# A change to a kernel

A Trainium2 kernel in raw Bass. Each change is traced through the code before it is run; then its result is given, and at the end why.

## The inputs

From the reference program:

~~~python
D_MODEL = 1024
BATCH = 1
SEQ = 1024
DEPTH = 2
N_A_LAYERS = DEPTH // 2
N_B_LAYERS = DEPTH - N_A_LAYERS
M_HEADS = 4
M_V_DIM = D_MODEL // M_HEADS
M_QK_DIM = M_V_DIM // 2
M_CHUNK = 128
GATE_CAP = 15.0
M_IN_DIM = 2 * M_HEADS * M_QK_DIM + 2 * D_MODEL + 2 * M_HEADS
A_HEADS = 16
A_KV_HEADS = 4
A_GROUP = A_HEADS // A_KV_HEADS
A_HEAD_DIM = 64
WINDOW = 128
ROPE_DIM = A_HEAD_DIM // 4
ROPE_THETA = 500000.0
D_FF = 4 * D_MODEL
DEEPNORM_ALPHA = (2 * DEPTH) ** 0.25
DEEPNORM_BETA = (8 * DEPTH) ** -0.25
LN_EPS = 1e-5
RMS_EPS = 1e-6
N_MOD = 6
kernel_name = "yoco_mlstm_swa_sink_hybrid"
F32 = jnp.float32
_drawn_inputs = setup_inputs
def setup_inputs(seed: int = 0) -> dict:
    key = jax.random.key(seed)
    ks = jax.random.split(key, 24)
    nrm = jax.random.normal
    D = D_MODEL
    kv_dim = A_KV_HEADS * A_HEAD_DIM
    x = nrm(ks[0], (BATCH, SEQ, D), F32)
    c = nrm(ks[1], (BATCH, D), F32)
    offsets = jax.random.randint(ks[2], (BATCH, 1), 0, 1024, dtype=jnp.int32)
    positions = offsets + jnp.arange(SEQ, dtype=jnp.int32)[None, :]
    ada_w = nrm(ks[3], (DEPTH, D, N_MOD * D), F32) * (0.1 * D ** -0.5)
    ada_b = nrm(ks[4], (DEPTH, N_MOD * D), F32) * 0.01
    kv_ada_w = nrm(ks[5], (D, 2 * D), F32) * (0.1 * D ** -0.5)
    kv_ada_b = nrm(ks[6], (2 * D,), F32) * 0.01
    a_w_in = nrm(ks[7], (N_A_LAYERS, D, M_IN_DIM), F32) * D ** -0.5
    b_i = nrm(ks[8], (N_A_LAYERS, M_HEADS), F32) * 0.01
    b_f = jnp.linspace(3.0, 6.0, M_HEADS, dtype=F32)[None, :] + nrm(ks[9], (N_A_LAYERS, M_HEADS), F32) * 0.01
    a_b_gates = jnp.concatenate([b_i, b_f], axis=-1)
    a_norm_w = 1.0 + 0.02 * nrm(ks[10], (N_A_LAYERS, D), F32)
    a_w_out = nrm(ks[11], (N_A_LAYERS, D, D), F32) * (D ** -0.5 * DEEPNORM_BETA)
    w_k = nrm(ks[12], (D, kv_dim), F32) * D ** -0.5
    w_v = nrm(ks[13], (D, kv_dim), F32) * (D ** -0.5 * DEEPNORM_BETA)
    w_kv = jnp.concatenate([w_k, w_v], axis=-1)
    b_w_q = nrm(ks[14], (N_B_LAYERS, D, A_HEADS * A_HEAD_DIM), F32) * D ** -0.5
    b_sinks = nrm(ks[15], (N_B_LAYERS, A_HEADS), F32) * 0.5
    b_w_o = nrm(ks[16], (N_B_LAYERS, A_HEADS * A_HEAD_DIM, D), F32) * ((A_HEADS * A_HEAD_DIM) ** -0.5 * DEEPNORM_BETA)
    mlp_w_up = nrm(ks[17], (DEPTH, D, D_FF), F32) * D ** -0.5
    mlp_w_down = nrm(ks[18], (DEPTH, D_FF, D), F32) * (D_FF ** -0.5 * DEEPNORM_BETA)
    ln_g = 1.0 + 0.02 * nrm(ks[19], (2 * DEPTH, D), F32)
    ln_b = 0.02 * nrm(ks[20], (2 * DEPTH, D), F32)
    return {"x": x, "c": c, "positions": positions, "ada_w": ada_w, "ada_b": ada_b,
            "kv_ada_w": kv_ada_w, "kv_ada_b": kv_ada_b, "a_w_in": a_w_in, "a_b_gates": a_b_gates,
            "a_norm_w": a_norm_w, "a_w_out": a_w_out, "w_kv": w_kv, "b_w_q": b_w_q,
            "b_sinks": b_sinks, "b_w_o": b_w_o, "mlp_w_up": mlp_w_up, "mlp_w_down": mlp_w_down,
            "ln_g": ln_g, "ln_b": ln_b}
def setup_inputs(seed=0):
    import zlib
    import numpy as np
    out = dict(_drawn_inputs(seed))
    spreads = {}
    factors = {'ada_b': 4.497,
     'kv_ada_w': 4.989,
     'kv_ada_b': 30.505,
     'a_norm_w': 26.567,
     'b_sinks': 38.656}
    for name, (base, spread) in spreads.items():
        noise = np.random.default_rng([zlib.crc32(name.encode()), seed]).standard_normal(out[name].shape)
        drawn = base * np.exp(spread * noise) if base else spread * noise
        out[name] = __import__('jax').numpy.asarray(drawn.astype(out[name].dtype))
    for name, factor in factors.items():
        out[name] = (out[name] * factor).astype(out[name].dtype)
    return out
~~~

## The kernel

This version passes the check below. Parts that the changes do not touch are left out, as marked.

~~~python
import math
from contextlib import ExitStack
import numpy as np
import concourse.bass as bass
from concourse import mybir
F32 = mybir.dt.float32
F32R = mybir.dt.float32r
I32 = mybir.dt.int32
ALU = mybir.AluOpType
ACT = mybir.ActivationFunctionType
P = 128
S = 1024
D = 1024
DFF = 4 * D
T = S // P
K = D // P
HALF = 512
H = 4
DV = D // H
HC = H * T
# ... lines 21 to 23 left out
HD = 64
GROUP = 4
ROT = HD // 4
# ... lines 27 to 36 left out
SC_M0, SH_M0, G_M0, SH_F0, SC_F0, G_F0, SH_KV, SC_KV, SH_M1, SC_M1, G_M1, SH_F1, SC_F1, G_F1 = range(14)
NVEC = 14
# ... lines 39 to 46 left out
RING = 3
# ... lines 48 to 65 left out
    before = [x for x in range(w) if slot_of(x) == slot_of(w)]
# ... lines 67 to 73 left out
def load_order():
    out = []
    def ada(v, ks=range(K)):
# ... lines 77 to 109 left out
ORDER = load_order()
NUMBER = {x: n for n, x in enumerate(ORDER)}
LOADS_MLP0, LOADS_MLP1 = NUMBER["w", W_MLP0 + 4], NUMBER["w", W_MLP1 + 4]
N_LOADS = len(ORDER)
# ... lines 114 to 179 left out
def build(nc, stream, early, xt, x, consts, out):
    ctx = ExitStack()
    def sb(name, shape, dt=F32, where=ctx):
        return where.enter_context(nc.sbuf_tensor(name, shape, dt))
    def sem(name):
        return ctx.enter_context(nc.semaphore(name))
    with ctx:
# ... lines 187 to 194 left out
        stage = sb("stage", [P, 2, D])
        scratch = sb("scratch", [P, 2, HALF])
        acc = sb("acc", [P, D])
        mods = sb("mods", [P, NVEC, K])
        mulv = sb("mulv", [P, 5, K])
        addv = sb("addv", [P, 5, K])
        fcols = sb("fcols", [P, 7, K])
        ident = sb("ident", [P, P])
        ones = sb("ones", [P, 1])
        cs = sb("cs", [P, 2, K])
# ... lines 205 to 207 left out
        neghalf = sb("neghalf", [P, H])
# ... lines 209 to 213 left out
        gate_row = sb("gate_row", [P, H * (DV + 1)])
        with ExitStack() as a:
            negm = sb("negm", [HC, P], where=a)
            winter = sb("winter", [HC, P], where=a)
            cols = sb("cols", [P, 5, HC], where=a)
# ... lines 219 to 236 left out
        with ExitStack() as a:
            probst = sb("probst", [P, 2, HALF], where=a)
# ... lines 239 to 255 left out
        ps = ctx.enter_context(nc.psum_tensor("ps", [P, 8, HALF], F32))
        M = RING
        X = RING + 1
        rows_dram = nc.dram_tensor("rows_dram", (2, HC, P), F32, kind="Internal").ap()
        resid_dram = nc.dram_tensor("resid_dram", (T, P, D), F32, kind="Internal").ap()
# ... lines 261 to 266 stand in the diff
        loads_used = sem("loads_used")
        scaled = sem("scaled")
        hi_ready = sem("hi_ready")
        released = sem("released")
# ... lines 271 to 278 left out
        sum_done = sem("sum_done")
        sum_read = sem("sum_read")
# ... lines 281 to 345 left out
        def early_chunk(vec, k):
            return (early_place if vec else aux)[:, k * D:(k + 1) * D]
        class Steps:
            def __init__(self, eng, s):
                self.eng, self.sem, self.n = eng, s, 0
            def mark(self, ins):
                ins.then_inc(self.sem, 1)
                self.n += 1
                self.eng.wait_ge(self.sem, self.n)
        def wait_evac(eng, g, i=0, per=0):
# ... lines 356 to 359 left out
            eng.wait_ge(s, count[before] + 1 + per * i)
# ... lines 361 to 374 left out
        def loaded(eng, n, i=0, per=0):
            eng.wait_ge(stage_loaded[n % 2], 16 * (n // 2 + 1) + 8 * per * i)
        block = ctx.enter_context(nc.Block())
        @block.sync
        def _(sp):
            sp.dma_start(cs[:, 0, :], consts["c"]).then_inc(c_in, 16)
            for vec in range(2):
# ... lines 382 to 389 stand in the diff
                    sp.wait_ge(loads_used, 2 * i + (b - 1))
                    sp.dma_start(stage[:, b, :], stream[2 * i + b]).then_inc(stage_loaded[b], 16)
            for t in range(T):
                sp.wait_ge(final_ready, t + 1)
                sp.dma_start(out[t * P:(t + 1) * P, :], resid[:, t, 0:D]).then_inc(stored, 16)
            sp.wait_ge(stored, 16 * T)
# ... lines 396 to 401 stand in the diff
                pool.dma_start(rows_dram[w], src[:]).then_inc(rows_out, 16)
            pool.wait_ge(rows_out, 32)
            def chunk_rows(w, c, dst, landed):
                src = rows_dram[w].rearrange("(h t) n -> t h n", t=T)[c]
                pool.dma_start(dst, src.partition_broadcast(P)).then_inc(landed, 16)
# ... lines 407 to 418 left out
            for c in range(T):
# ... lines 420 to 422 left out
                pool.tensor_tensor(mean, mean, neghalf[:], ALU.pow).then_inc(rms_ready, 1)
# ... lines 424 to 463 left out
            for dst, src in ((lnrows[:, 1, :], "ln_g"), (acc[:], "ln_b")):
                pool.dma_start(dst, consts[src][1].partition_broadcast(P)).then_inc(rows_in, 16)
            pool.wait_ge(rows_in, 64)
            pool.tensor_scalar(lnrows[:, 1, :], lnrows[:, 1, :], ALPHA, None, ALU.mult)
            pool.tensor_scalar(acc[:], acc[:], ALPHA, None, ALU.mult).then_inc(rows_ready, 1)
# ... lines 469 to 495 left out
        def _(act):
            act.dma_start(mods[:], consts["mod_bias"]).then_inc(mod_bias_in, 16)
            for dst, name in ((ident[:], "ident"), (fcols[:], "fcols"),
                              (pair_sum[:], "pair_sum"), (gw[:], "gate_w")):
                act.dma_start(dst, consts[name]).then_inc(consts_in, 16)
            act.dma_start(gt[:, 0, :], consts["gate_b"].partition_broadcast(P)).then_inc(consts_in, 16)
            act.wait_ge(c_in, 16)
            act.activation(cs[:, 1, :], cs[:, 0, :], ACT.Exp, scale=-1.0).then_inc(gate_e, 1)
            def split(n, w, i=0, per=0):
                if is_scaled(w):
                    act.wait_ge(scaled, SCALED_BEFORE[n] + 1 + 4 * i)
                else:
                    loaded(act, n, i, per)
                former = former_in_slot(w)
                if former is not None:
                    if early_release(former):
                        act.wait_ge(released, early_release(former))
                    else:
                        act.wait_ge(group_done, groups_through(former) + 24 * i)
                act.activation(whi[:, slot_of(w), :], stage[:, n % 2, :], ACT.Copy).then_inc(hi_ready, 1)
# ... lines 516 to 524 stand in the diff
                act.wait_ge(u_made, k + 1)
                act.wait_ge(u_made_by_act, k + 1)
                act.activation(uhi[:, k, :], resid[:, k, 0:S], ACT.Copy).then_inc(u_hi, 1)
            act.wait_ge(consts_in, 80)
            act.activation(gws[:, :, 0:8], gw[:], ACT.Copy).then_inc(gate_e, 1)
            splits(2, 3)
# ... lines 531 to 539 left out
            splits(4, 5, 6)
            act.wait_ge(gate_m, 1)
            act.activation(scratch[0:16], ps[0:16, X:X + 2, :], ACT.Copy).then_inc(gate_e, 1)
# ... lines 543 to 549 left out
            splits(7)
            evac_qk(2)
            splits(8)
            evac_qk(3)
            splits(9)
            evac_qk(4)
            splits(10)
# ... lines 557 to 613 left out
            def make_u(event, t, mul, add):
                cut = slice(t * P, (t + 1) * P)
# ... lines 616 to 625 left out
            def make_gate_row(g):
                for half in range(2):
                    act.wait_ge(group_done, g + half + 1)
                    act.activation(gate_row[:, half * HALF:(half + 1) * HALF], ps[:, (g + half) % RING, :],
                                   ACT.Identity, bias=ones[:, 0:1]).then_inc(act_evac, 1)
# ... lines 631 to 658 left out
            def mlp_up(first, w0, load0, h0, i=0, per=0):
                for u in range(8):
                    f, half = UP[u]
                    cut = slice(half * HALF, (half + 1) * HALF)
                    act.wait_ge(group_done, first + u + 1 + 24 * i)
                    act.activation(h_whole[:, f, cut], ps[:, (first + u) % RING, :], ACT.Relu).then_inc(act_evac, 1)
                    act.wait_ge(relu_sq, h0 + u + 1 + 8 * i)
                    act.activation(hhi[:, f, cut], h_whole[:, f, cut], ACT.Copy).then_inc(h_hi, 1)
# ... lines 667 to 684 left out
            def evac_kt(t):
                act.wait_ge(kt_done, t + 1)
                act.activation(kt[:, :, t * P:(t + 1) * P],
                               ps[:, M, 0:2 * P].rearrange("p (m n) -> p m n", m=2), ACT.Copy).then_inc(kt_evac, 1)
# ... lines 689 to 704 left out
            def exps(n):
                p, r = n // 2, n % 2
                lo, small, dst = P if p % T == 0 else 0, att[:, p % 2], probs_of(n)
# ... lines 708 to 722 left out
            def out_hi(p):
# ... lines 724 to 727 left out
                act.activation(uhi[:, 4 * m:4 * m + 4, b * P:(b + 1) * P],
                               ps[:, X + 3, :].rearrange("p (k n) -> p k n", k=4), ACT.Copy).then_inc(at_hi, 1)
# ... lines 730 to 736 left out
            for p in range(PAIRS):
# ... lines 738 to 746 left out
                splits(*LATE.get(p, ()))
            splits(114, 115)
            for t in range(T):
# ... lines 750 to 752 left out
                if t == 4:
                    splits(116, 117)
                if t >= LAG:
                    make_u(TR_LN2, t - LAG, mulv[:, 4, :], addv[:, 4, :])
            for t in range(T - LAG, T):
                make_u(TR_LN2, t, mulv[:, 4, :], addv[:, 4, :])
# ... lines 759 to 764 left out
        def _(v):
            step = Steps(v, dve_step)
            v.memset(ones[:], 1.0).then_inc(gate_v, 1)
            v.wait_ge(gate_e, 1)
            v.wait_ge(c_in, 16)
            step.mark(v.tensor_scalar(cs[:, 1, :], cs[:, 1, :], 1.0, None, ALU.add))
            step.mark(v.reciprocal(cs[:, 1, :], cs[:, 1, :]))
            step.mark(v.tensor_tensor(cs[:, 0, :], cs[:, 0, :], cs[:, 1, :], ALU.mult))
            def ada(n, k, i=0, per=0):
                loaded(v, n, i, per)
                if k == 0:
                    ins = v.tensor_scalar(acc[:], stage[:, n % 2, :], cs[:, 0, 0:1], None, ALU.mult)
                else:
                    v.wait_ge(loads_used, n + per * i)
                    ins = v.scalar_tensor_tensor(acc[:], stage[:, n % 2, :], cs[:, 0, k:k + 1], acc[:],
                                                 ALU.mult, ALU.add)
                ins.then_inc(loads_used, 1)
# ... lines 782 to 791 stand in the diff
                if is_scaled(w):
                    loaded(v, n, i, per)
                    src = stage[:, n % 2, :]
                    gate = gate_row[:, 0:D]
                    if W_OUT <= w < W_MLP0 or W_OP <= w < W_MLP1:
                        nh = (w - W_OUT if w < W_MLP0 else w - W_OP) // 4
                        src = src.rearrange("p (k n) -> p k n", k=2)
                        gate = gate[:, nh * HALF:(nh + 1) * HALF].unsqueeze(1).to_broadcast([P, 2, HALF])
                    v.tensor_tensor(src, src, gate, ALU.mult).then_inc(scaled, 1)
            def low(n, w, i=0, per=0):
                v.wait_ge(hi_ready, WEIGHTS_BEFORE[n] + 1 + 8 * i)
                v.tensor_tensor(wlo[:, slot_of(w), :], stage[:, n % 2, :], fr(whi[:, slot_of(w), :]),
                                ALU.subtract).then_inc(loads_used, 1)
            def preps(*blocks):
                for w in blocks:
# ... lines 807 to 813 stand in the diff
                    return
                step.mark(v.tensor_tensor(addv[:, j, :], mulv[:, j, :], fcols[:, 3 + ln, :], ALU.mult))
                step.mark(v.tensor_tensor(addv[:, j, :], addv[:, j, :], mods[:, sh, :], ALU.add))
                step.mark(v.tensor_tensor(mulv[:, j, :], mulv[:, j, :], fcols[:, ln, :], ALU.mult))
            def first_u(k):
                v.wait_ge(xt_in[k], 16)
                v.tensor_scalar(resid[:, k, 0:HALF], resid[:, k, 0:HALF], mulv[:, 0, k:k + 1], addv[:, 0, k:k + 1],
                                ALU.mult, ALU.add).then_inc(u_made, 1)
# ... lines 822 to 855 stand in the diff
            v.wait_ge(gate_m, 2)
            v.tensor_tensor(gt[:, 1, :].rearrange("p (g t) -> p g t", t=T),
                            ps[:, M, 0:T * 8].rearrange("p (t g) -> p g t", g=8),
                            gt[:, 0, :].rearrange("p (g t) -> p g t", t=T), ALU.add).then_inc(gate_v, 1)
# ... lines 860 to 872 left out
            preps(7)
# ... lines 874 to 876 left out
            step.mark(v.tensor_copy(row[:, 0:2, :], ps[0:HC, M, 0:2 * P].rearrange("p (a n) -> p a n", a=2)))
# ... lines 878 to 881 left out
            preps(8)
# ... lines 883 to 886 left out
            step.mark(v.tensor_copy(gt[0:1, 3, :], ps[0:1, M, 0:2 * HC]))
            step.mark(v.tensor_tensor(sums, ends, sums, ALU.add))
            for h in range(H):
                part = slice(h * T, (h + 1) * T)
# ... lines 891 to 906 left out
            v.tensor_copy(cols[:], ps[:, M, 0:5 * HC].rearrange("p (a n) -> p a n", a=5)).then_inc(gate_v, 1)
# ... lines 908 to 910 left out
            def evac_v(nh, t):
                g = FIRST["v"] + T * nh + t
                v.wait_ge(group_done, g + 1)
                dst = resid[:, t, :].rearrange("p (h n) -> p h n", h=H)[:, 2 * nh:2 * nh + 2, 0:DV]
                v.tensor_copy(dst, ps[:, g % RING, :].rearrange("p (h n) -> p h n", h=2)).then_inc(dve_evac, 1)
# ... lines 916 to 940 left out
            def apply_gate(nh, t):
# ... lines 942 to 944 left out
                part = two_heads(t, nh)
                e = e.rearrange("p (h n) -> p h n", h=2)
                v.scalar_tensor_tensor(part, e, 1.0, part, ALU.add, ALU.mult).then_inc(gated, 1)
# ... lines 948 to 950 left out
            def take_raw(c, pair):
# ... lines 952 to 954 left out
                v.tensor_copy(r[:, 2 * pair:2 * pair + 2], ps[:, X + 2:X + 4, DV])
                v.tensor_copy(two_heads(c, pair), ps[:, X + 2:X + 4, 0:DV]).then_inc(raw_ready, 1)
            def update(c, h):
                if c < T - 1:
                    v.wait_ge(state_done, H * c + h + 1)
                    v.scalar_tensor_tensor(cstate[:, h, :], cstate[:, h, :],
                                           cols[:, 4, h * T + c:h * T + c + 1],
                                           ps[:, M, 0:DV + 1], ALU.mult, ALU.add).then_inc(c_updated, 1)
            for c in range(T):
# ... lines 964 to 974 left out
                step.mark(v.tensor_tensor(r, r, cols[:, 3, :].rearrange("p (h t) -> p h t", t=T)[:, :, c],
# ... lines 976 to 984 left out
                if c in (2, 4):
                    preps(19 + c // 2)
                if c == T - 1:
                    preps(22, 23)
                update(c, 3)
# ... lines 990 to 996 stand in the diff
                last.then_inc(diag_ready, 1)
            def gate_row_made(name):
                v.wait_ge(act_evac, ACT_BEFORE[FIRST[name] + 2])
            def take_u(event, t, mul, add):
                cut = slice(t * P, (t + 1) * P)
                v.wait_ge(tr_done, 2 * (event + t) + 2)
                for k in range(4):
                    src = ps[:, X + 2 * (t % 2) + 1, k * P:(k + 1) * P]
                    if add is None:
                        last = v.tensor_scalar(u_whole[:, 4 + k, cut], src, mul[:, 4 + k:5 + k], None, ALU.mult)
                    else:
                        last = v.tensor_scalar(u_whole[:, 4 + k, cut], src, mul[:, 4 + k:5 + k],
                                               add[:, 4 + k:5 + k], ALU.mult, ALU.add)
                last.then_inc(tr_taken[1], 1)
            def make_lo(event, t):
                for j in range(2):
                    v.wait_ge(ut_hi, 2 * (event + t) + j + 1)
                    cut = slice(t * P, (t + 1) * P)
                    v.tensor_tensor(ulo[:, 4 * j:4 * j + 4, cut], u_whole[:, 4 * j:4 * j + 4, cut],
                                    fr(uhi[:, 4 * j:4 * j + 4, cut]), ALU.subtract).then_inc(ut_ready, 1)
            take_mod(G_F0)
            diagonal(G_M0)
            for t in range(T):
                if t == 4:
                    gate_row_made("gm0")
                    preps(24, 25)
                if t == T - 2:
                    preps(26, 27)
# ... lines 1025 to 1041 left out
            def add_out(g, t, nh, alpha):
                v.wait_ge(group_done, g + 1)
                dst = resid[:, t, nh * HALF:(nh + 1) * HALF]
# ... lines 1045 to 1095 left out
            def mlp_chunk(first, w0, load0, h0, i=0, per=0, with_ada=False, tail=None, residual=None):
                for u in range(8):
                    f, half = UP[u]
                    cut = slice(half * HALF, (half + 1) * HALF)
                    q = h_whole[:, f, cut]
# ... lines 1101 to 1103 left out
                    if w < N_W:
                        scale(load0 + u, w, i, per)
                    v.wait_ge(h_hi, h0 + u + 1 + 8 * i)
                    v.tensor_tensor(hlo[:, f, cut], q, fr(hhi[:, f, cut]), ALU.subtract).then_inc(h_ready, 1)
                    if w < N_W:
                        low(load0 + u, w, i, per)
# ... lines 1110 to 1112 left out
                for d in range(16):
# ... lines 1114 to 1117 left out
                    v.wait_ge(h_written, before + (t + 1 if residual else T))
                    v.wait_ge(group_done, g + 1 + 24 * i)
                    v.wait_ge(dve_evac, DVE_BEFORE[g] - 15 + 16 * i)
                    dst = resid[:, t, nh * HALF:(nh + 1) * HALF]
# ... lines 1122 to 1128 stand in the diff
                    if tail and nh == 1:
                        v.wait_ge(dve_evac, DVE_BEFORE[g] + 1)
                        tail(t)
            end = CHUNKS - 1
# ... lines 1133 to 1137 left out
            modulation(2, SC_KV, SH_KV, ln=1)
            modulation(3, SC_M1, SH_M1, ln=1)
            modulation(4, SC_F1, SH_F1, ln=2)
            def tail_kv(t):
                if t == T - 1:
                    preps(98, 99)
                norm(1, t)
                if t >= LAG:
                    take_u(TR_KV, t - LAG, mulv[:, 2, :], addv[:, 2, :])
# ... lines 1147 to 1150 left out
            for t in range(T - LAG, T):
                take_u(TR_KV, t, mulv[:, 2, :], addv[:, 2, :])
# ... lines 1153 to 1156 left out
            def rotate(src, dst, heads, t):
                def table(a, n):
                    return rope[:, t, a:a + n].unsqueeze(1).to_broadcast([P, heads, n])
                part = rtmp[:, :, 0:heads, :]
                step.mark(v.tensor_copy(dst, src))
                v.tensor_tensor(part[:, 1, :, 0:RH], src[:, :, RH:ROT], table(ROT, RH), ALU.mult)
                step.mark(v.tensor_tensor(part[:, 1, :, RH:ROT], src[:, :, 0:RH], table(ROT + RH, RH), ALU.mult))
                ins = v.tensor_tensor(part[:, 0], src[:, :, 0:ROT], table(0, ROT), ALU.mult)
                ins.then_inc(dve_evac, 1)
            def finish_rotation(dst, heads):
                part = rtmp[:, :, 0:heads, :]
                v.tensor_tensor(dst[:, :, 0:ROT], part[:, 0], part[:, 1], ALU.add).then_inc(roped, 1)
            for t in range(T):
# ... lines 1170 to 1178 left out
                dst = probs[:, t % 2, 0, :].rearrange("p (h d) -> p h d", d=HD)
# ... lines 1180 to 1193 left out
            def rotate_q(nh, t):
# ... lines 1195 to 1197 left out
                dst = resid[:, t, nh * HALF:(nh + 1) * HALF].rearrange("p (h d) -> p h d", d=HD)
# ... lines 1199 to 1220 left out
            def totals(n):
                p, cut = n // 2, slice(n % 2 * GROUP, (n % 2 + 1) * GROUP)
# ... lines 1223 to 1225 left out
                v.reciprocal(small[:, 5, cut], small[:, 5, cut]).then_inc(den_ready, 1)
            def out_lo(p):
                m, b = p // T, p % T
                cut = slice(b * P, (b + 1) * P)
                v.wait_ge(at_hi, p + 1)
                v.tensor_tensor(ulo[:, 4 * m:4 * m + 4, cut], ps[:, X + 3, :].rearrange("p (k n) -> p k n", k=4),
                                fr(uhi[:, 4 * m:4 * m + 4, cut]), ALU.subtract).then_inc(at_ready, 1)
            def affine_kv(t):
# ... lines 1234 to 1236 left out
                v.tensor_tensor(resid[:, t, 0:D], resid[:, t, 0:D], acc[:], ALU.add).then_inc(h_written, 1)
# ... lines 1238 to 1274 left out
            for t in range(T):
# ... lines 1276 to 1279 left out
                if t == 4:
                    gate_row_made("gf1")
                    preps(116, 117)
                if t >= LAG:
                    take_u(TR_LN2, t - LAG, mulv[:, 4, :], addv[:, 4, :])
# ... lines 1285 to 1287 left out
            for t in range(T - LAG, T):
                take_u(TR_LN2, t, mulv[:, 4, :], addv[:, 4, :])
# ... lines 1290 to 1307 left out
        def _(pe):
            def product(dst, left_hi, left_lo, right_hi, right_lo, start, stop):
                pe.matmul(dst, left_hi, right_hi, start=start, stop=False)
                pe.matmul(dst, left_hi, right_lo, start=False, stop=False)
                return pe.matmul(dst, left_lo, right_hi, start=False, stop=stop)
# ... lines 1313 to 1334 stand in the diff
                    wait_evac(pe, g + half)
                    for k in range(4):
                        last = pe.matmul(ps[:, (g + half) % RING, k * P:(k + 1) * P],
                                         ones[:, 0:1].to_broadcast([P, P]),
                                         acc[:, (4 * half + k) * P:(4 * half + k + 1) * P], start=True, stop=True)
                    last.then_inc(group_done, 1)
            def by_token(g, w0, t, part=(0, 1, 2, 3)):
                for j in part:
                    w = w0 + j
                    if t == 0:
                        need(w)
# ... lines 1346 to 1348 left out
                    for kk in range(2):
                        k = 2 * j + kk
                        cut, col = slice(t * P, (t + 1) * P), slice(kk * HALF, (kk + 1) * HALF)
                        last = product(ps[:, g % RING, :], uhi[:, k, cut], ulo[:, k, cut], whi[:, s, col],
# ... lines 1353 to 1355 left out
                if part[-1] == 3:
                    last.then_inc(group_done, 1)
            def last_two(g, w0):
                for n in range(2):
                    wait_evac(pe, g + n)
                for j in range(4):
                    s = slot_of(w0 + j)
                    for n in range(2):
                        cut = slice((T - 2 + n) * P, (T - 1 + n) * P)
                        for kk in range(2):
                            k, col = 2 * j + kk, slice(kk * HALF, (kk + 1) * HALF)
                            last = product(ps[:, (g + n) % RING, :], uhi[:, k, cut], ulo[:, k, cut], whi[:, s, col],
# ... lines 1368 to 1372 left out
            def transpose_tile(event, t, src, by_pairs=False):
                for j in range(2):
                    n = 2 * (event + t) + j
                    if n >= 4:
                        pe.wait_ge(tr_taken[j], n // 2 - 1)
                    for k in range(4):
                        at = k // 2 * HALF + j * DV + k % 2 * P if by_pairs else (4 * j + k) * P
# ... lines 1380 to 1394 stand in the diff
                                       start=(k == 0), stop=(k == K - 1))
                        if k == K - 1:
                            last.then_inc(group_done, 1)
            def qk_head(n, halves=(0, 1)):
                need(n)
                for half in halves:
                    g = FIRST["qk"] + 2 * n + half
                    wait_evac(pe, g)
                    cut = slice(half * HALF, (half + 1) * HALF)
                    s = slot_of(n)
                    for k in range(K):
                        col = slice(k * P, (k + 1) * P)
                        last = product(ps[:, g % RING, :], whi[:, s, col], wlo[:, s, col], uhi[:, k, cut],
                                       ulo[:, k, cut], start=(k == 0), stop=(k == K - 1))
# ... lines 1409 to 1415 stand in the diff
                for k in range(K):
                    pe.matmul(ps[0:16, X + half, :], gws[:, k, :], uhi[:, k, cut], start=(k == 0), stop=False)
                    last = pe.matmul(ps[0:16, X + half, :], gws[:, k, :], ulo[:, k, cut], start=False,
                                     stop=(k == K - 1))
# ... lines 1420 to 1422 left out
            for t in range(T):
                last = pe.matmul(ps[:, M, t * 8:(t + 1) * 8], scratch[0:16, t // 4, t % 4 * P:(t % 4 + 1) * P],
# ... lines 1425 to 1428 left out
            for j in range(2):
                last = pe.transpose(ps[0:HC, M, j * P:(j + 1) * P], gt[:, 1, j * HC:(j + 1) * HC], ident[:])
# ... lines 1431 to 1434 left out
            for j, r in enumerate((2, 4)):
                last = pe.matmul(ps[0:1, M, j * HC:(j + 1) * HC], row[:, r, P - 1:P], ident[0:HC, 0:HC],
# ... lines 1437 to 1440 left out
            pe.matmul(ps[0:HC, M, 0:1], gt[0:1, 2, HC:2 * HC], ones[0:1, 0:1], start=True,
# ... lines 1442 to 1444 left out
            for j, src in enumerate((row[:, 3, :], winter[:], row[:, 5, :], row[:, 6, :])):
                pe.transpose(ps[:, M, j * HC:(j + 1) * HC], src, ident[0:HC, 0:HC])
            pe.matmul(ps[:, M, 4 * HC:5 * HC], winter[:, P - 1:P].to_broadcast([HC, P]), ident[0:HC, 0:HC],
# ... lines 1448 to 1467 left out
            for nh in range(2):
                for t in range(T):
                    g = FIRST["v"] + T * nh + t
                    by_token(g, W_V + 4 * nh, t)
                    if nh == 1 and t == 0:
                        sum_vector(SH_F0)
# ... lines 1474 to 1476 left out
            sum_vector(SC_F0)
            def numerators(c, pair):
# ... lines 1479 to 1482 left out
                for h in (2 * pair, 2 * pair + 1):
                    val = resid[:, c, h * (DV + 1):(h + 1) * (DV + 1)]
                    last = pe.matmul(ps[:, X + 2 + h % 2, 0:DV + 1], qk[:, c, (H + h) * P:(H + h + 1) * P], val,
                                     start=True, stop=(c == 0))
                    if c:
                        pe.wait_ge(c_updated, H * (c - 1) + h + 1)
                        last = pe.matmul(ps[:, X + 2 + h % 2, 0:DV + 1], qk[:, c, h * P:(h + 1) * P],
                                         cstate[:, h, :], start=False, stop=True)
                    last.then_inc(num_done, 1)
            def state(c, h):
                if c < T - 1:
# ... lines 1494 to 1497 left out
                    pe.matmul(ps[:, M, 0:DV + 1], ktok[:, c % 2, h, :], val, start=True,
                              stop=True).then_inc(state_done, 1)
            for c in range(T):
                if c + 1 < T:
                    scores_and_keys(c + 1)
# ... lines 1503 to 1509 stand in the diff
                by_token(FIRST["o0"] + c, W_O, c, part=(2,))
                state(c, 2)
                by_token(FIRST["o0"] + c, W_O, c, part=(3,))
                state(c, 3)
            for t in range(T):
# ... lines 1515 to 1518 left out
                if t == 0:
                    pe.wait_ge(c_updated, H * (T - 1))
                    sum_vector(G_F0)
# ... lines 1522 to 1535 left out
            def second_half(name, gate, n, w0, ln, event, vec=None):
                for t in range(T):
                    g = half_group(name, t)
                    by_token(g, w0, t)
                    if t == 0 and vec:
                        sum_vector(vec)
# ... lines 1542 to 1546 left out
            def mlp_chunk(first, w0, load0, h0, i=0, per=0, with_ada=False, tail=None, head=None):
                for u in range(8):
                    f, half = UP[u]
                    g = first + u
                    if half == 0:
                        pe.wait_ge(loads_used, load0 + (CHUNK_LOADS.index(f) + 1 if f >= 2 else 0) + per * i)
                    pe.wait_ge(ut_ready, 2 * ((TR_LN0 if w0 < W_KV else TR_LN2) + T // 2 * (half + 1)))
                    wait_evac(pe, g, i, 16 if ENGINES[g - RING] == "D" else 8)
                    cut = slice(half * HALF, (half + 1) * HALF)
                    for k in range(K):
                        col = slice(k * P, (k + 1) * P)
                        last = product(ps[:, g % RING, :], whi[:, f % 2, col], wlo[:, f % 2, col],
                                       uhi[:, k, cut], ulo[:, k, cut], start=(k == 0), stop=(k == K - 1))
# ... lines 1560 to 1562 left out
                pe.wait_ge(loads_used, load0 + CHUNK_LOADS.index(7) + 1 + per * i)
                for d in range(16):
# ... lines 1565 to 1569 left out
                    cut, col = slice(t * P, (t + 1) * P), slice(nh * HALF, (nh + 1) * HALF)
                    for f in range(4):
                        last = product(ps[:, g % RING, :], hhi[:, f, cut], hlo[:, f, cut], whi[:, 2 + f, col],
                                       wlo[:, 2 + f, col], start=(f == 0), stop=(f == 3))
                    last.then_inc(group_done, 1)
                    if with_ada and d == 11:
                        sum_vector(SC_KV, i, load0 + 15, per)
# ... lines 1577 to 1583 left out
                      tail=lambda t: normed(TR_KV, 1, t))
            normed(TR_KV, 1, T - 2)
            def k_transposed(t):
                pe.wait_ge(roped, t + 1)
# ... lines 1588 to 1594 stand in the diff
            def q_input(t):
                pe.wait_ge(xhat_ready, T + t + 1)
                transpose_tile(TR_Q, t, resid[:, t, :])
            for t in range(T):
# ... lines 1599 to 1611 left out
            def query(nh, t, part=(0, 1, 2, 3)):
                pe.wait_ge(ut_ready, 2 * (TR_Q + t) + 2)
                by_token(QUERY_GROUP["q", nh, t], W_Q + 4 * nh, t, part)
# ... lines 1615 to 1622 left out
            def make_scores(p, half):
# ... lines 1624 to 1628 left out
                for gg in range(2):
                    g = 2 * half + gg
                    for r in range(2):
                        part, at = slice(r * HD, (r + 1) * HD), gg * 2 * P
# ... lines 1633 to 1700 left out
def arrange(inputs):
    f = {k: np.asarray(a) for k, a in inputs.items()}
    ada = [f["ada_w"][0].reshape(K, P, 6, D), f["kv_ada_w"].reshape(K, P, 2, D), f["ada_w"][1].reshape(K, P, 6, D)]
# ... lines 1704 to 1715 left out
    blocks = [up_blocks(a_in[:, 0:2 * nq]), half_blocks(a_in[:, 2 * nq:2 * nq + D]),
# ... lines 1717 to 1723 left out
    blocks = np.concatenate(blocks)
    stream = np.empty((N_LOADS, P, D), np.float32)
    for n, x in enumerate(ORDER):
        stream[n] = blocks[x[1]] if x[0] == "w" else ada[where[x[1]][0]][x[2], :, where[x[1]][1]]
# ... lines 1728 to 1760 left out
~~~

## The check

Each version is built for the chip and then run in the instruction-level simulator with its race detector on. The run must end, and the outputs must be finite and agree with the reference within bounds. A version can fail by a data race, a semaphore race, a deadlock, NaN or inf, wrong values, a read of memory that it has not written, or a refusal by the build. The simulator fills memory that was never written with NaN and refuses most reads of bytes that still belong to an earlier tile.

## Change 1, to the kernel above

~~~diff
--- before.py
+++ after.py
@@ -261,6 +261,7 @@
         stage_loaded = [sem("stage_loaded0"), sem("stage_loaded1")]
         early_in = [[sem(f"early_in{vec}_{k}") for k in range(K)] for vec in range(2)]
         mod_bias_in = sem("mod_bias_in")
+        shift_sums = sem("shift_sums")
         first_mod = sem("first_mod")
         u_made_by_act = sem("u_made_by_act")
         early_sum = sem("early_sum")
@@ -382,8 +383,9 @@
                 for k in range(K):
                     sp.dma_start(early_chunk(vec, k),
                                  early[2 * vec + k // 4][:, k % 4 * D:(k % 4 + 1) * D]).then_inc(early_in[vec][k], 16)
-                sp.dma_start(stage[:, vec, :], stream[vec]).then_inc(stage_loaded[vec], 16)
             for k in range(K):
+                if k < 2:
+                    sp.dma_start(stage[:, k, :], stream[k]).then_inc(stage_loaded[k], 16)
                 sp.dma_start(resid[:, k, 0:S], xt[k]).then_inc(xt_in[k], 16)
             with sp.Fori(1, N_LOADS // 2) as i:
                 for b in range(2):
@@ -396,6 +398,7 @@
         @block.gpsimd
         def _(pool):
             step = Steps(pool, pool_step)
+            step.mark(pool.memset(neghalf[:], -0.5))
             pool.wait_ge(gate_v, 11)
             pool.wait_ge(gate_e, 7)
             for w, src in enumerate((negm, winter)):
@@ -516,9 +519,11 @@
             def splits(*blocks):
                 for w in blocks:
                     split(NUMBER["w", w], w)
-            splits(0, 1)
-            act.wait_ge(first_mod, 1)
+            splits(0)
             for k in range(K):
+                if k == 1:
+                    splits(1)
+                act.wait_ge(first_mod, 1 if k < 2 else 2)
                 act.wait_ge(xt_in[k], 16)
                 act.activation(resid[:, k, HALF:S], resid[:, k, HALF:S], ACT.Identity, scale=mulv[:, 0, k:k + 1],
                                bias=addv[:, 0, k:k + 1]).then_inc(u_made_by_act, 1)
@@ -782,10 +787,10 @@
             def adas(vec, ks=range(K)):
                 for k in ks:
                     if k == 0 and vec:
-                        v.wait_ge(sum_done, vec)
+                        v.wait_ge(sum_done, vec - 1)
                     ada(NUMBER["ada", vec, k], k)
             def take_mod(vec, i=0):
-                v.wait_ge(sum_done, vec + 1 + i)
+                v.wait_ge(sum_done, (vec if vec else 1) + i)
                 dst = mods[:, vec + i, :]
                 v.tensor_tensor(dst, ps[:, M, 0:K], dst, ALU.add).then_inc(sum_read, 1)
             def scale(n, w, i=0, per=0):
@@ -807,7 +812,7 @@
                     scale(NUMBER["w", w], w)
                     low(NUMBER["w", w], w)
             def modulation(j, sc, sh, ln=None, inv=1.0):
-                v.wait_ge(sum_read, max(sc, sh) + 1)
+                v.wait_ge(sum_read, max(sc, sh))
                 step.mark(v.tensor_scalar(mulv[:, j, :], mods[:, sc, :], 1.0, inv, ALU.add, ALU.mult))
                 if ln is None:
                     step.mark(v.tensor_copy(addv[:, j, :], mods[:, sh, :]))
@@ -822,34 +827,45 @@
             def first_low(k):
                 v.wait_ge(u_hi, k + 1)
                 v.tensor_tensor(ulo[:, k, :], resid[:, k, 0:S], fr(uhi[:, k, :]), ALU.subtract).then_inc(u_ready, 1)
-            def take_early(vec):
-                bank, dst = (M, X)[vec], mods[:, vec, :]
-                v.wait_ge(sum_done, vec + 1)
-                step.mark(v.tensor_tensor(dst, ps[:, bank, 0:K], dst, ALU.add))
-                v.tensor_tensor(dst, ps[:, bank, K:2 * K], dst, ALU.add).then_inc(sum_read, 1)
-            for vec, total in ((SC_M0, acc[:]), (SH_M0, gate_row[:, 0:D])):
-                for k in range(K - 1):
-                    v.wait_ge(early_in[vec][k], 16)
-                    if k == 0:
-                        ins = v.tensor_scalar(total, early_chunk(vec, k), cs[:, 0, 0:1], None, ALU.mult)
-                    else:
-                        v.wait_ge(early_sum, (K - 1) * vec + k)
-                        ins = v.scalar_tensor_tensor(total, early_chunk(vec, k), cs[:, 0, k:k + 1], total,
-                                                     ALU.mult, ALU.add)
-                    ins.then_inc(early_sum, 1)
-                    if vec and k == 2:
-                        preps(0)
+            def early_part(vec, k, cut=slice(0, D)):
+                total = (acc[:], gate_row[:])[vec][:, cut]
+                v.wait_ge(early_in[vec][k], 16)
+                if k == 0:
+                    ins = v.tensor_scalar(total, early_chunk(vec, k)[:, cut], cs[:, 0, 0:1], None, ALU.mult)
+                else:
+                    v.wait_ge(early_sum, K * vec + k)
+                    ins = v.scalar_tensor_tensor(total, early_chunk(vec, k)[:, cut], cs[:, 0, k:k + 1], total,
+                                                 ALU.mult, ALU.add)
+                ins.then_inc(early_sum, 1)
+            for k in range(K):
+                early_part(SC_M0, k)
+            for k in range(4):
+                early_part(SH_M0, k)
             v.wait_ge(mod_bias_in, 16)
-            take_early(SC_M0)
-            preps(1)
-            take_early(SH_M0)
-            modulation(0, SC_M0, SH_M0)
-            v.memset(neghalf[:], -0.5).then_inc(first_mod, 1)
+            take_mod(SC_M0)
+            v.wait_ge(sum_read, 1)
+            step.mark(v.tensor_scalar(mulv[:, 0, :], mods[:, SC_M0, :], 1.0, None, ALU.add))
+            for k in range(4, K - 1):
+                early_part(SH_M0, k)
+            for half in range(2):
+                early_part(SH_M0, K - 1, slice(half * HALF, (half + 1) * HALF))
+            def take_shift(part, cols):
+                v.wait_ge(shift_sums, part + 1)
+                v.tensor_tensor(addv[:, 0, cols], ps[:, X + part, cols], mods[:, SH_M0, cols],
+                                ALU.add).then_inc(first_mod, 1)
+            take_shift(0, slice(0, 2))
+            v.wait_ge(first_mod, 1)
             first_u(0)
+            preps(0)
+            first_u(1)
+            take_shift(1, slice(2, K))
+            v.wait_ge(first_mod, 2)
             for k in range(K):
-                if k + 1 < K:
-                    first_u(k + 1)
                 first_low(k)
+                if k == 0:
+                    preps(1)
+                if k + 2 < K:
+                    first_u(k + 2)
             v.wait_ge(gate_e, 2)
             v.tensor_tensor(gws[:, :, 8:16], gw[:], fr(gws[:, :, 0:8]), ALU.subtract).then_inc(gate_v, 1)
             preps(2, 3, 4, 5, 6)
@@ -990,7 +1006,7 @@
             apply_gate(0, T - 1)
             step.mark(v.tensor_scalar(fcols[:, 6, :], fcols[:, 6, :], 0.5, None, ALU.mult))
             def diagonal(vec):
-                v.wait_ge(sum_read, vec + 1)
+                v.wait_ge(sum_read, vec)
                 for k in range(K):
                     last = v.tensor_scalar(acc[:, k * P:(k + 1) * P], ident[:], mods[:, vec, k:k + 1], None,
                                            ALU.mult)
@@ -1122,7 +1138,7 @@
                     v.tensor_tensor(dst, ps[:, g % RING, :], dst, ALU.add).then_inc(dve_evac, 1)
                     if with_ada and 1 <= d <= K:
                         if d == 1:
-                            v.wait_ge(sum_done, SC_KV + i)
+                            v.wait_ge(sum_done, SC_KV - 1 + i)
                         ada(load0 + 8 + d - 1, d - 1, i, per)
                     if with_ada and d == 14:
                         take_mod(SC_KV, i)
@@ -1313,22 +1329,20 @@
             def need(w):
                 pe.wait_ge(loads_used, NUMBER["w", w] + 1)
             def sum_vector(vec, i=0, load=None, per=0):
-                pe.wait_ge(loads_used, (NUMBER["ada", vec, K - 1] if load is None else load) + 1 + per * i)
-                pe.wait_ge(sum_read, vec + i)
+                if vec == SC_M0:
+                    pe.wait_ge(early_sum, K)
+                else:
+                    pe.wait_ge(loads_used, (NUMBER["ada", vec, K - 1] if load is None else load) + 1 + per * i)
+                    pe.wait_ge(sum_read, vec - 1 + i)
                 for k in range(K):
                     last = pe.matmul(ps[:, M, k:k + 1], acc[:, k * P:(k + 1) * P], ones[:, 0:1], start=True, stop=True)
                 last.then_inc(sum_done, 1)
-            def sum_early(vec):
-                bank, total = (M, X)[vec], (acc, gate_row)[vec]
-                pe.wait_ge(early_sum, (K - 1) * (vec + 1))
-                for k in range(K):
-                    pe.matmul(ps[:, bank, k:k + 1], total[:, k * P:(k + 1) * P], ones[:, 0:1], start=True, stop=True)
-                pe.wait_ge(early_in[vec][K - 1], 16)
-                chunk = early_chunk(vec, K - 1)
-                for k in range(K):
-                    last = pe.matmul(ps[:, bank, K + k:K + k + 1], chunk[:, k * P:(k + 1) * P], cs[:, 0, K - 1:K],
-                                     start=True, stop=True)
-                last.then_inc(sum_done, 1)
+            def sum_shift(part, blocks):
+                for k in blocks:
+                    pe.wait_ge(early_sum, 2 * K + (0 if k < K // 2 else 1))
+                    last = pe.matmul(ps[:, X + part, k:k + 1], gate_row[:, k * P:(k + 1) * P], ones[:, 0:1], start=True,
+                                     stop=True)
+                last.then_inc(shift_sums, 1)
             def build_row(g, n):
                 pe.wait_ge(diag_ready, n)
                 for half in range(2):
@@ -1380,15 +1394,16 @@
                         last = pe.transpose(ps[:, X + n % 4, k * P:(k + 1) * P], src[:, at:at + P], ident[:])
                     last.then_inc(tr_done, 1)
             pe.wait_ge(gate_v, 1)
-            sum_early(SC_M0)
-            sum_early(SH_M0)
+            sum_vector(SC_M0)
+            sum_shift(0, range(2))
+            sum_shift(1, range(2, K))
             def first_groups():
-                need(0)
-                need(1)
                 for k in range(K):
                     pe.wait_ge(u_ready, k + 1)
                     for g in range(RING):
                         n, half = divmod(g, 2)
+                        if k == 0 and half == 0:
+                            need(n)
                         cut, col = slice(half * HALF, (half + 1) * HALF), slice(k * P, (k + 1) * P)
                         s = slot_of(n)
                         last = product(ps[:, g, :], whi[:, s, col], wlo[:, s, col], uhi[:, k, cut], ulo[:, k, cut],
@@ -1409,7 +1424,7 @@
                     last.then_inc(group_done, 1)
             first_groups()
             pe.wait_ge(consts_in, 80)
-            pe.wait_ge(sum_read, 2)
+            pe.wait_ge(first_mod, 2)
             pe.wait_ge(gate_v, 2)
             for half in range(2):
                 cut = slice(half * HALF, (half + 1) * HALF)
@@ -1503,7 +1518,7 @@
                 numerators(c, 0)
                 by_token(FIRST["o0"] + c, W_O, c, part=(0, 1))
                 if c == 0:
-                    pe.wait_ge(sum_read, SC_F0 + 1)
+                    pe.wait_ge(sum_read, SC_F0)
                 state(c, 0)
                 numerators(c, 1)
                 state(c, 1)
@@ -1588,7 +1603,7 @@
                 if t:
                     pe.wait_ge(kt_evac, t)
                 else:
-                    pe.wait_ge(sum_read, NVEC)
+                    pe.wait_ge(sum_read, NVEC - 1)
                 for m in range(2):
                     last = pe.transpose(ps[:, M, m * P:(m + 1) * P], probs[:, t % 2, 0, m * P:(m + 1) * P], ident[:])
                 last.then_inc(kt_done, 1)
~~~

### Trace

**Step 1. Hunks in order.**
- A new semaphore `shift_sums`.
- SP: the loads of `stage[:, 0/1]` now both stand behind all 16 early chunks, each just ahead of the `xt` load of the same number.
- Pool: `neghalf` memset added through `step.mark`.
- ACT: `splits(1)` moves to k == 1; the wait on `first_mod` becomes 1 for k < 2, else 2.
- DVE: `adas`, `take_mod`, `modulation`, `diagonal` and the `with_ada` wait lower their counts by one.
- DVE: the opening is rewritten with `early_part`, `take_shift` and a new interleave (acc, gate_row, mods, mulv, addv; banks M, X, X+1).
- PE: `sum_early` goes; `sum_vector(SC_M0)` and `sum_shift` arrive; `need` moves inside `first_groups`; the gate product waits on `first_mod` 2; two `sum_read` constants fall by one.

**Step 2. The `early_sum` count.** Vector 0, k = 0 has no wait and increments to 1. k = 1 waits K*0+1 = 1, k = 4 waits 4, k = 7 waits 7, leaving 8. Vector 1, k = 0 writes `gate_row`, leaving 9. k = 1 waits 9, k = 4 waits 12, k = 6 waits 14 and leaves 15. Both halves of k = 7 wait 15, leaving 16 and 17. Each accumulation therefore follows its predecessor's completion. `gate_row` is 4*257 = 1028 wide, and the cuts 0:1024, 0:512 and 512:1024 lie inside it.

**Step 3. Can PE sum a column before it is complete?** `sum_vector(SC_M0)` waits `early_sum` ≥ 8, the whole of acc. `sum_shift` waits 16 for k < 4 and 17 from k = 4. Blocks 0 to 3 are columns 0:512, written last by half 0 (increment 16). Blocks 4 to 7 are 512:1024 (increment 17). Only DVE increments this semaphore, and its queue is strict FIFO in the Trainium skill's ScalarE/VectorE account (its PSUM page), so 16 cannot come from half 1. While PE reads 0:512, DVE writes 512:1024: disjoint bytes. `ones` is covered by `pe.wait_ge(gate_v, 1)`.

**Step 4. PSUM banks.** M = 3, X = 4. `sum_vector` writes bank 3, and DVE's `take_mod(SC_M0)` reads it after `sum_done` 1. PE next touches bank 4 (blocks 0, 1), then bank 5 (blocks 2 to 7). `take_shift(0)` waits `shift_sums` 1, the increment of block 1's matmul, and reads bank 4 columns 0:2; the only concurrent PE write is to bank 5. `take_shift(1)` waits 2 and reads bank 5 while PE may be in banks 0 to 2. Does `start=True` on each block erase a neighbour? The Trainium skill's PSUM page says it clears bits and not data, and no column accumulates here. Each DVE add has one PSUM input, which is legal.

The gate product later writes banks 4 and 5 behind `pe.wait_ge(first_mod, 2)`, incremented by the second read of those banks. That also covers bank 3, since DVE passed `v.wait_ge(sum_read, 1)` earlier. The removed `sum_read` 2 wait is thus replaced in full.

**Step 5. Are mulv and addv ready for their readers?** `mods` has its bias by `mod_bias_in`. mods[:,0] is finished at `sum_read` 1, which DVE waits for before writing `mulv[:, 0, :]`; `step.mark` waits for that write. The removed second operation multiplied by 1.0, so values hold. `addv[:, 0, 0:2]` is complete at `first_mod` 1, and 2:8 at 2. `first_u(0)` and `first_u(1)` use columns 0 and 1 after the wait on 1; `first_u(2)` onwards follows the wait on 2. ACT at k = 0, 1 waits 1, and from k = 2 waits 2. While ACT reads addv column 1, DVE may write columns 2:8, other bytes. mods[:,1] keeps only its bias now; no printed reader of it remains.

**Step 6. Deadlock in the opening?** ACT: `splits(0)` needs only stage 0, giving `hi_ready` 1. At k = 0 it needs `first_mod` 1 and `u_made` 1. DVE: `first_u(0)` gives `u_made` 1; `preps(0)` needs `hi_ready` 1; `first_u(1)` gives `u_made` 2; `take_shift(1)` needs PE alone.
Then DVE k = 0: `first_low(0)` needs `u_hi` 1, which ACT can give; `preps(1)` needs `hi_ready` 2, and ACT issues `splits(1)` at k = 1 before any new wait; `first_u(2)` follows. Middle trip k = 3: `u_hi` 4 needs `u_made` 4, from `first_u(3)` issued at k = 1. k = 5 issues `first_u(7)`; k = 7 finds `u_made` 8 already reached. PE waits only on these and nothing here waits on its groups. SP has no wait before the `Fori`. No cycle.

**Step 7. `need` inside `first_groups`.** g = 0 is (n 0, half 0): `need(0)`. g = 1 reuses n 0. g = 2 is (1, 0): `need(1)`. Both run at k = 0 before the first read of that slot, and `loads_used` 1 and 2 come from the two `low` calls in order. The `Fori` refill of stage 0 waits `loads_used` 1, and `low` itself waited for ACT's split, so both readers are done.

**Step 8. The shifted counts.** There are now 13 sums: vector 0, then 2 to 13. After vector v ≥ 2 the count is v.
- `take_mod(2)` waits `sum_done` 2; SC_KV = 7 waits 7+i.
- `adas(2)` waits 1, the PE read of acc for vector 0; `adas(3)` waits 2.
- `sum_vector(2)` waits `sum_read` 1; vector 7 waits 6+i.
- `with_ada` waits 7-1+i = 6+i.
- `modulation(1)` waits max(4, 3) = 4; KV waits max(7, 6) = 7.
- `diagonal(2)` waits 2; the state product waits SC_F0 = 4.
- `k_transposed(0)` waits 13, exactly the total reached.

Every printed wait agrees. Whether an unprinted line holds another absolute count cannot be seen.

**Step 9. `neghalf` on Pool.** The memset has its own completion wait before everything else on Pool, and the printed `pow` reader is on Pool. The lost DVE write leaves no `first_mod` increment short, since the two `take_shift` calls supply 1 and 2. `pool_step` is counted by `Steps`, so later marks shift with it.

**Step 10. Reuse of memory.** `early_place` and `aux` are defined in unprinted lines. Every chunk read is now on DVE, before `take_shift(0)` in its FIFO; writes of uhi and ulo follow `first_mod` 1, as before. whi slots 0 and 1 were already written without any wait on the early chunks. The later rewrite of `gate_row` waits on `group_done`, whose increments follow `sum_shift` in PE's order, and matmuls complete in program order by the Trainium skill's TensorE page.

**Step 11. Weighing.** No printed line yields a fault. The riskiest new access is ACT's and DVE's use of addv columns 0 and 1 before the rest exists, closed by `act.wait_ge(first_mod, 1 if k < 2 else 2)` and `v.wait_ge(first_mod, 1)`, with `v.wait_ge(first_mod, 2)` ahead of DVE's use of the rest. The residual risk is an unprinted count of `sum_read` or `sum_done`, which would show as a hang. The forecast is a pass.

Verdict before the run: it passes the check (chance of passing: 88 in 100).

### Result

The version passed the check.

## Why change 1 passed

A near version read memory that it had not written, or went out of bounds:

~~~text
RuntimeError: Attempt to read data for sbuf tensor neghalf (id: 26) accessed memory that's uninitialized
~~~

From that version to this one:

~~~diff
--- before.py
+++ after.py
@@ -399,4 +399,5 @@
         def _(pool):
             step = Steps(pool, pool_step)
+            step.mark(pool.memset(neghalf[:], -0.5))
             pool.wait_ge(gate_v, 11)
             pool.wait_ge(gate_e, 7)
~~~

The change deletes `v.memset(neghalf[:], -0.5).then_inc(first_mod, 1)` from the Vector engine's opening. Two duties hung on that line: the `first_mod` increment and the only printed write of `neghalf`. The two `take_shift` calls supply the increments. The data needs a new writer, because Pool still runs `pool.tensor_tensor(mean, mean, neghalf[:], ALU.pow)`.

That writer is `step.mark(pool.memset(neghalf[:], -0.5))`, the first instruction after `Steps` on Pool. `mark` does `ins.then_inc(self.sem, 1)` and `self.eng.wait_ge(self.sem, self.n)`, so the memset has completed before Pool issues anything later. The wait makes that order explicit; the printed `pow` reads the same whole `neghalf[:]` that the memset writes, and no run shown here tests the memset without the wait.

The near version differs by that one line, and its message names `neghalf` as uninitialized memory. The message does not name the reader; it is likely the `pow`, the printed one. In the kernel before the change, the Vector memset stood ahead of the Vector work that Pool awaits through `pool.wait_ge(gate_v, 11)`.

The deciding rule, here that `neghalf` must be written before it is read, is the checker's and shows in the message. What a chip would compute from the unwritten bytes is not run.

The trace in hindsight. The forecast was right. Step 9 decided it: it found the Pool memset, its completion wait and the `pow` reader. Step 11 named `addv` as the riskiest access; the near run shows `neghalf` to be another point that a single line holds.

Step 5 is false in "no printed reader of it remains": `take_shift` reads `mods[:, SH_M0, cols]`, index 1, twice, as the bias it adds to the sums. Step 4 is false, without harm, in "while PE may be in banks 0 to 2": `first_groups` starts with `pe.wait_ge(u_ready, k + 1)`, and the first `u_ready` increment comes from `first_low(0)`, which DVE issues only after `v.wait_ge(first_mod, 2)`, so PE has not begun those banks when `take_shift(1)` reads.

Step 8's `modulation(1)` rests on a left-out call, and step 10 on the unprinted `early_place` and `aux`. The pass settles, for the simulator, the doubt about an unprinted `sum_read` or `sum_done` count.

To carry over. When an edit deletes an instruction that both writes a buffer and increments a semaphore, check separately who now supplies the increment and who now writes the buffer before its first read on any engine.
